# A change to a kernel

A Trainium2 kernel in raw Bass. Each change is traced through the code before it is run; then its result is given, and at the end why.

## The inputs

From the reference program:

~~~python
D_MODEL = 1024
BATCH = 1
SEQ = 256
DEPTH = 2
ROPE_THETA = 10000.0
EPS = 1e-6
LN_EPS = 1e-5
MLA_H = 8
MLA_NOPE = 64
MLA_ROPE = 32
MLA_V = 64
Q_LORA = 256
KV_LORA = 128
ATTN_BLOCK = 128
GDN_H = 4
GDN_DK = 128
GDN_DV = 128
CONV_W = 4
GDN_CHUNK = 64
ML_H = 4
ML_DK = 64
ML_DV = 128
ML_CHUNK = 64
SWA_H = 8
SWA_KV = 2
SWA_D = 64
WINDOW = 128
N_EXPERTS = 64
N_GROUPS = 8
TOPK_GROUPS = 4
TOP_K = 8
D_EXPERT = 256
D_SHARED = 256
ROUTED_SCALE = 2.5
DISPATCH_BLOCK = 128
DN_ALPHA = (2 * DEPTH) ** 0.25
DN_BETA = (8 * DEPTH) ** -0.25
EV_SIZES = (Q_LORA, KV_LORA + MLA_ROPE, GDN_H * GDN_DK, GDN_H * GDN_DK, GDN_H * GDN_DV, GDN_H, GDN_H, GDN_H * GDN_DV)
OD_SIZES = (ML_H * ML_DK, ML_H * ML_DK, ML_H * ML_DV, ML_H, ML_H, ML_H * ML_DV, SWA_H * SWA_D, SWA_KV * SWA_D, SWA_KV * SWA_D)
EV_IN = sum(EV_SIZES)
OD_IN = sum(OD_SIZES)
EV_MIX = MLA_H * MLA_V + GDN_H * GDN_DV
OD_MIX = ML_H * ML_DV + SWA_H * SWA_D
kernel_name = "hybrid_mla_gdn_mlstm_swa_moe_deepnorm"
~~~

The reference program's inputs, by name, type and shape:

~~~text
x: float32 [1, 256, 1024]
positions: int32 [1, 256]
ev_w_in: float32 [1, 1024, 2472]
mla_q_norm: float32 [1, 256]
mla_w_qb: float32 [1, 256, 768]
mla_kv_norm: float32 [1, 128]
mla_w_kvb: float32 [1, 128, 1024]
gdn_conv: float32 [1, 4, 1536]
gdn_a_log: float32 [1, 4]
gdn_dt_bias: float32 [1, 4]
gdn_norm: float32 [1, 128]
ev_w_out: float32 [1, 1024, 1024]
od_w_in: float32 [1, 1024, 2312]
mlstm_b_i: float32 [1, 4]
mlstm_b_f: float32 [1, 4]
mlstm_norm: float32 [1, 512]
swa_sinks: float32 [1, 8]
od_w_out: float32 [1, 1024, 1024]
ln1_g: float32 [2, 1024]
ln1_b: float32 [2, 1024]
router_w: float32 [2, 1024, 64]
router_b: float32 [2, 64]
moe_w_gate: float32 [2, 64, 1024, 256]
moe_w_up: float32 [2, 64, 1024, 256]
moe_w_down: float32 [2, 64, 256, 1024]
shared_w_gate: float32 [2, 1024, 256]
shared_w_up: float32 [2, 1024, 256]
shared_w_down: float32 [2, 256, 1024]
ln2_g: float32 [2, 1024]
ln2_b: float32 [2, 1024]
~~~

## The kernel

This version passes the check below. Parts that the changes do not touch are left out, as marked.

~~~python
from contextlib import ExitStack
import numpy as np
import concourse.bass as bass
from concourse import mybir
F32 = mybir.dt.float32
BF16 = mybir.dt.bfloat16
F32R = mybir.dt.float32r
I32 = mybir.dt.int32
ALU = mybir.AluOpType
ACT = mybir.ActivationFunctionType
AX = mybir.AxisListType
P = 128
D = 1024
S = 256
NT = S // P
KD = D // P
BANK = 512
N_EXP = 64
GROUPS = 8
GROUP = N_EXP // GROUPS
TOP_GROUPS = 4
TOP_K = 8
FE = 256
KF = FE // P
# ... lines 25 to 30 stand in the diff
RMS_EPS = 1e-6
NEG = -1e30
OFF_GROUP = -3.0e38
TAKEN = -3.3e38
MLA_H, MLA_N, MLA_R, MLA_V = 8, 64, 32, 64
# ... lines 36 to 39 left out
LH, LK, LV = 4, 64, 128
WH, WKV, WD = 8, 2, 64
ROPE_THETA = 10000.0
def named(**parts):
    return type("Parts", (), parts)
# ... lines 45 to 51 left out
class Chain:
    def __init__(self, eng, sem):
        self.eng, self.sem, self.n = eng, sem, 0
    def __call__(self, instruction):
        self.n += 1
        instruction.then_inc(self.sem, 1)
        self.eng.wait_ge(self.sem, self.n)
def over(ap, axis, n):
    v = ap.unsqueeze(axis)
    shape = list(v.shape)
    shape[axis] = n
    return v.to_broadcast(shape)
def persistent(ctx, nc):
    def sb(name, shape, dt=F32):
        return ctx.enter_context(nc.sbuf_tensor(name, shape, dt))
# ... lines 67 to 85 left out
    k.ident = sb("identity", [P, P])
    k.ident_bf = sb("identity_bf", [P, P], BF16)
    k.ones = sb("ones", [P, P])
    k.ones_bf = sb("ones_bf", [P, P], BF16)
    k.before_bf = sb("before_bf", [P, P], BF16)
    k.slot_no = sb("slot_no", [P, SLOTS])
    k.earlier8 = sb("earlier8", [P, GROUPS, GROUPS])
    k.pass_no = sb("pass_no", [MAX_OVER, 1])
    k.psum = ctx.enter_context(nc.psum_tensor("psum", [P, 8, BANK], F32))
    k.over_dram = nc.dram_tensor("overflow_table", [MAX_OVER, 4], I32, kind="Internal").ap()
# ... lines 96 to 143 left out
def layer_norm_vector(nc, dve, step, s, k, w, mix_ready, together):
    def statistics(t):
        for half in range(2):
# ... lines 147 to 151 left out
        nc.vector.bn_aggr(w.meanvar[:, t, :], w.bn[:, t, :, :]).then_inc(s.variance, 1)
# ... lines 153 to 156 left out
    def finish(t):
        dve.wait_ge(s.centred, t + 1)
        step(nc.vector.tensor_tensor(w.resid[:, t, :], w.resid[:, t, :], k.ln[:, 0, :], ALU.mult))
        nc.vector.tensor_tensor(k.x[:, t, :], w.resid[:, t, :], k.ln[:, 1, :], ALU.add).then_inc(s.normed, 1)
# ... lines 161 to 166 left out
def layer_norm_scalar(nc, act, s, w):
    nc.scalar.activation(w.early[:], w.ln_eps[:], ACT.Sqrt)
    for t in range(NT):
# ... lines 170 to 173 left out
        nc.scalar.activation(w.resid[:, t, :], w.resid[:, t, :], ACT.Identity, scale=w.rstd[:, t:t + 1],
                             bias=w.shift[:, t:t + 1]).then_inc(s.centred, 1)
def layer_norm_gpsimd(nc, pool, s, k, w):
    pool.wait_ge(s.centred, 1)
# ... lines 178 to 185 stand in the diff
        for c in range(2):
            for t in range(NT):
                last = nc.tensor.transpose(k.psum[:, b, c * S + t * P:c * S + (t + 1) * P],
                                           k.x[:, t, 2 * b + c:D:KD], k.ident[:])
# ... lines 190 to 195 left out
def expert_semaphores(ctx, nc, layer):
    return semaphores(ctx, nc, f"experts{layer}", "router gu0 gu1 dn0 dn1")
def load_up(sp, k, d, layer, slot, e, sem):
    sp.dma_start(k.w_up[slot][:, 0:1].rearrange("p a k f -> p a (k f)"),
                 d.moe_w_gate[layer, bass.ds(e, 1)].rearrange("e (p k) f -> p e (k f)", k=KD)).then_inc(sem, 16)
    sp.dma_start(k.w_up[slot][:, 1:2].rearrange("p a k f -> p a (k f)"),
                 d.moe_w_up[layer, bass.ds(e, 1)].rearrange("e (p k) f -> p e (k f)", k=KD)).then_inc(sem, 16)
def load_down(sp, k, d, layer, slot, e, sem):
    sp.dma_start(k.w_down[slot][:], d.moe_w_down[layer, bass.ds(e, 1)].rearrange("e (j p) n -> p (e j) n", p=P)).then_inc(sem, 16)
def load_early_experts(sp, k, d, layer, x, places_0_1_free):
    sp.dma_start(k.router_w[:], d.router_w[layer].rearrange("(p k) e -> p k e", k=KD)).then_inc(x.router, 16)
    sp.dma_start(k.router_b[:], d.router_b[layer:layer + 1].to_broadcast([P, N_EXP])).then_inc(x.router, 16)
    for e in range(2):
        places_0_1_free(e)
        load_up(sp, k, d, layer, e, e, x.gu0)
    for e in range(2):
        load_down(sp, k, d, layer, e, e, x.dn0)
def moe_layer(nc, k, d, layer, x, out=None, fetch_next=None):
    ctx = ExitStack()
# ... lines 215 to 240 stand in the diff
    score = sb("score", [P, NT, N_EXP])
    biased = sb("biased", [P, NT, N_EXP])
    top8 = sb("top8", [P, NT * GROUPS, 8])
    gscore = sb("group_score", [P, NT, GROUPS])
# ... lines 245 to 249 left out
    best8 = sb("best8", [P, NT, 8])
    taken = sb("taken", [P, NT, N_EXP])
    sel = sb("sel", [P, NT, N_EXP])
    sel_bf = sb("sel_bf", [P, NT, N_EXP], BF16)
# ... lines 254 to 260 stand in the diff
    shT = sb("shared_hT", [P, NT, KF, P])
    count = sb("expert_tokens", [MAX_OVER, N_EXP])
    c1 = sb("over_64", [MAX_OVER, N_EXP])
    c2 = sb("over_128", [MAX_OVER, N_EXP])
    c3 = sb("extra_before", [MAX_OVER, N_EXP])
    table = sb("table", [MAX_OVER, 4])
    table_i = sb("table_i", [MAX_OVER, 4], I32)
    back_i = sb("back_i", [P, MAX_OVER, 4], I32)
    back = sb("back", [P, MAX_OVER, 4])
    shifted = sb("shifted", [P, NT, 2])
# ... lines 271 to 308 stand in the diff
    def pe_down(slots, half, bank):
        for j in range(KF):
            for e in range(2):
                last = nc.tensor.matmul(k.psum[e * SLOTS:(e + 1) * SLOTS, bank, :], hT[:, j * P + e * SLOTS:j * P + (e + 1) * SLOTS],
                                        k.w_down[slots[e]][:, j, half * BANK:(half + 1) * BANK],
                                        start=j == 0, stop=j == KF - 1)
        return last
    def flat(ap):
        return ap.rearrange("p a b -> p (a b)")
    gu, dn = [x.gu0, x.gu1], [x.dn0, x.dn1]
    with nc.Block(no_gpsimd_drain=True) as block:
        @block.sync
        def _(sp):
            sp.dma_start(shared_w[:, 0], d.shared_w_gate[layer].rearrange("(p k) f -> p k f", k=KD)).then_inc(s.shared_w, 16)
            sp.dma_start(shared_w[:, 1], d.shared_w_up[layer].rearrange("(p k) f -> p k f", k=KD)).then_inc(s.shared_w, 16)
            sp.dma_start(shared_wd, d.shared_w_down[layer].rearrange("(j p) n -> p j n", p=P)).then_inc(s.shared_w, 16)
# ... lines 325 to 327 left out
            for i, src in enumerate((d.ln2_g, d.ln2_b)):
                sp.dma_start(k.ln[:, i, :], src[layer:layer + 1].to_broadcast([P, D])).then_inc(s.tables, 16)
            def refill_up(p, i, par):
                sp.wait_ge(s.up, p - 1)
# ... lines 332 to 349 left out
            with sp.If(n_over > 0):
                sp.wait_ge(s.combined, PAIRS)
                with sp.Fori(0, (n_over + 1) // 2) as i:
                    experts = [sp.value_load(k.over_dram[bass.ds(2 * i + j, 1), 0:1], min_val=0,
# ... lines 354 to 366 left out
        def _(pe):
# ... lines 368 to 379 left out
            pe.wait_ge(s.score_T, 1)
# ... lines 381 to 383 left out
            last.then_inc(s.score_T_psum, 1)
# ... lines 385 to 387 left out
            for t in range(NT):
                nc.tensor.matmul(k.psum[:, 4, t * N_EXP:(t + 1) * N_EXP], k.before_bf[:], sel_bf[:, t, :],
                                 start=True, stop=t == 0)
                if t:
                    nc.tensor.matmul(k.psum[:, 4, t * N_EXP:(t + 1) * N_EXP], k.ones_bf[:], sel_bf[:, 0, :],
                                     start=False, stop=True)
            for t in range(NT):
                last = nc.tensor.matmul(k.psum[0:MAX_OVER, 4, 2 * N_EXP:3 * N_EXP], k.ones_bf[:, 0:MAX_OVER],
                                        sel_bf[:, t, :], start=t == 0, stop=t == NT - 1)
            last.then_inc(s.places, 1)
# ... lines 398 to 442 stand in the diff
            pair(1, 0, 1, second=True)
# ... lines 444 to 450 stand in the diff
                for j in range(KF):
                    last = nc.tensor.transpose(up_ps[:, (t * KF + j) * P:(t * KF + j + 1) * P],
                                               sh[:, t, j * P:(j + 1) * P], k.ident[:])
            last.then_inc(s.shared_hT_psum, 1)
# ... lines 455 to 468 left out
            pe.wait_ge(s.low_a, PAIRS)
            pe.wait_ge(s.low_b, PAIRS)
            with pe.If(n_over < 1):
                for t in range(NT):
                    for half in range(2):
                        pe_combine(1, t, (half,)).then_inc(s.y_ready, 1)
            with pe.If(n_over > 0):
                for t in range(NT):
                    pe_combine(1, t).then_inc(s.combined, 1)
# ... lines 478 to 492 stand in the diff
                    pe.wait_ge(s.v_low, 2 * i + 2)
                    pe_combine(0, 0)
                    pe_combine(0, 1).then_inc(s.v_combined, 1)
                nc.tensor.transpose(k.psum[:, 6, 0:P], k.ident[:], k.ident[:]).then_inc(s.y_ready, 2 * NT)
        @block.scalar
        def _(act):
            transpose_x_scalar(nc, act, s, k)
            act.wait_ge(s.logits, 1)
            nc.scalar.activation(score_T[:], k.psum[0:N_EXP, 4, 0:S], ACT.Sigmoid).then_inc(s.score_T, 1)
            act.wait_ge(s.score_T_psum, 1)
            nc.scalar.copy(flat(score[:]), k.psum[:, 4, S:S + NT * N_EXP]).then_inc(s.scores, 1)
# ... lines 504 to 545 stand in the diff
            act.wait_ge(s.eps, 1)
            layer_norm_scalar(nc, act, s, w)
# ... lines 548 to 560 stand in the diff
                pair(2 * i, 0)
                pair(2 * i + 1, 1)
            pool.wait_ge(s.tables, 32)
            layer_norm_gpsimd(nc, pool, s, k, w)
        @block.vector
# ... lines 566 to 576 stand in the diff
                                        ALU.mult).then_inc(s.shared_h, 1)
            dve.wait_ge(s.scores, 1)
            dve.wait_ge(x.router, 32)
            step(nc.vector.tensor_tensor(biased[:], score[:], over(k.router_b[:], 1, NT), ALU.add))
# ... lines 581 to 585 left out
            other, own = over(gscore[:], 2, GROUPS), over(gscore[:], 3, GROUPS)
# ... lines 587 to 600 left out
            nc.vector.tensor_copy(sel_bf[:], sel[:]).then_inc(s.selected, 1)
            dve.wait_ge(s.places, 1)
            for t in range(NT):
                step(nc.vector.scalar_tensor_tensor(place[:, t, :], k.psum[:, 4, t * N_EXP:(t + 1) * N_EXP], 1.0,
# ... lines 605 to 630 stand in the diff
            step(nc.vector.tensor_tensor(c1[:], c1[:], c2[:], ALU.add))
            step(nc.vector.tensor_tensor(c1[:], c1[:], c3[:], ALU.add))
            step(nc.vector.memset(c2[:], 0.0))
            step(nc.vector.tensor_tensor_scan(c3[:], c1[:], c2[:], 0.0, ALU.add, ALU.add))
            step(nc.vector.tensor_copy(table[:, 2:3], c3[:, N_EXP - 1:N_EXP]))
# ... lines 636 to 638 left out
            step(nc.vector.tensor_reduce(table[:, 1:2], c1[:], AX.X, ALU.add))
            step(nc.vector.tensor_tensor(table[:, 1:2], k.pass_no[:, 0:1], table[:, 1:2], ALU.subtract))
            step(nc.vector.tensor_scalar(table[:, 1:2], table[:, 1:2], 1.0, float(SLOTS), ALU.add, ALU.mult))
            step(nc.vector.tensor_scalar(table[:, 3:4], table[:, 0:1], N_EXP - 0.5, 4.0 * S, ALU.is_gt, ALU.mult))
# ... lines 643 to 649 stand in the diff
                                               ALU.mult).then_inc(s.h, 1)
# ... lines 651 to 679 stand in the diff
                nc.vector.tensor_copy(back[:], back_i[:]).then_inc(s.v_back, 1)
                dve.wait_ge(s.v_back, 1)
                dve.wait_ge(s.combined, PAIRS + 1)
                slot = over(k.slot_no[:], 1, NT)
                with dve.Fori(0, (n_over + 1) // 2) as i:
                    experts = [dve.value_load(k.over_dram[bass.ds(2 * i + j, 1), 0:1], min_val=0,
                                              max_val=N_EXP - 1) for j in range(2)]
                    dve.wait_ge(s.v_combined, i + 1)
                    for j, e in enumerate(experts):
                        nc.vector.tensor_scalar(shifted[:, :, j], place[:, :, bass.ds(e, 1)].rearrange("p t o -> p (t o)"),
# ... lines 690 to 704 stand in the diff
                                                   ALU.mult).then_inc(s.v_h, 1)
                    dve.wait_ge(s.v_high, 2 * i + 2)
                    nc.vector.tensor_tensor(low[:, 0:BANK], k.psum[:, 4, :], high[:, 0:BANK], ALU.subtract).then_inc(s.v_low, 1)
                    nc.vector.tensor_tensor(low[:, BANK:], turn_ps, high[:, BANK:], ALU.subtract).then_inc(s.v_low, 1)
# ... lines 709 to 711 left out
def flat(ap):
    return ap.rearrange("p a b -> p (a b)")
# ... lines 714 to 728 left out
    for kk in range(KD):
        last = nc.tensor.matmul(place, w[:, kk, (c % GH) * P:(c % GH + 1) * P], k.xT[:, kk, :],
                                start=kk == 0, stop=kk == KD - 1)
# ... lines 732 to 735 left out
        last = nc.vector.scalar_tensor_tensor(y, raw[:, i:i + S], e.cols[:, i * G_CHUNKS + c:i * G_CHUNKS + c + 1],
                                              y, ALU.mult, ALU.add)
# ... lines 738 to 740 left out
def even_first_loads(sp, k, d, first):
    win = d.ev_w_in[0].rearrange("(p k) n -> p k n", k=KD)
    sp.dma_start(k.x[:], d.x.rearrange("b (t p) n -> p (b t) n", p=P)).then_inc(first.x, 16)
    w0 = columns_of(k, 0)
    sp.dma_start(w0[:, :, 0:EV_LAT], win[:, :, 0:EV_LAT]).then_inc(first.w0, 16)
    sp.dma_start(w0[:, :, EV_LAT:EV_LAT + 2 * GH], win[:, :, EV_GATES:EV_Z]).then_inc(first.w0, 16)
def even_project(nc, k, d, e, first):
# ... lines 748 to 750 left out
    def sb(name, shape, dt=F32):
        return ctx.enter_context(nc.sbuf_tensor(f"evp_{name}", shape, dt))
# ... lines 753 to 762 left out
    with nc.Block(no_gpsimd_drain=True) as block:
        @block.sync
        def _(sp):
# ... lines 766 to 770 left out
            for i, sem in enumerate((s.w1, s.w2, k.s_gv_w)):
                sp.dma_start(columns_of(k, 1 + i), win[:, :, EV_G + i * GH * GD:EV_G + (i + 1) * GH * GD]).then_inc(sem, 16)
# ... lines 773 to 787 left out
        def _(pe):
            pe.wait_ge(first.x, 16)
# ... lines 790 to 792 left out
            nc.tensor.transpose(k.psum[:, 4, 0:nr], rows[:, :], k.ident[0:nr, 0:nr]).then_inc(s.rows_T, 1)
            pe.wait_ge(first.w0, 32)
# ... lines 795 to 807 left out
        def _(act):
            transpose_x_scalar(nc, act, s, k)
            act.wait_ge(s.rows_T, 1)
            nc.scalar.copy(e.cols[:], k.psum[:, 4, 0:n_conv + 3]).then_inc(s.rows, 1)
            for t in range(NT):
                act.wait_ge(s.lat_psum, t + 1)
                nc.scalar.copy(e.lat[:, t, :], k.psum[:, 5 + t, 0:EV_LAT + 2 * GH]).then_inc(s.lat, 1)
            act.wait_ge(s.angle, 2)
            nc.scalar.activation(flat(k.sin[:]), flat(ang[:]), ACT.Sin).then_inc(s.sines, 1)
            nc.scalar.activation(flat(k.cos[:]), flat(turns[:]), ACT.Sin, bias=k.eps[:, 1:2], scale=-1.0).then_inc(s.sines, 1)
            for c in range(QK_CHUNKS):
                act.wait_ge(s.g_psum, c + 1)
                nc.scalar.copy(raw[:, c, PAD:], k.psum[:, c % 4, 0:S]).then_inc(s.tap, 1)
# ... lines 821 to 851 left out
def attention_tensor(nc, pe, s, k, a, meanwhile=None):
    for t in range(NT):
# ... lines 854 to 865 left out
        for half in range(2):
# ... lines 867 to 873 left out
            last.then_inc(s.turned, 1)
        for half in range(2):
# ... lines 876 to 884 left out
def attention_scalar(nc, act, s, k, a, meanwhile=None):
    for t in range(NT):
# ... lines 887 to 896 left out
        for half in range(2):
            act.wait_ge(s.turned, 2 * t + half + 1)
            if t:
                act.wait_ge(s.done, half + 1)
            for kt in range(t + 1):
                nc.scalar.copy(a.pT[:, half, kt, :], k.psum[:, 2 * half + kt, :]).then_inc(s.pT, 1)
def attention_vector(nc, dve, step, s, k, a, meanwhile=None):
    for t in range(NT):
        keys = (t + 1) * P
        for b in range(4):
            dve.wait_ge(s.scores, 4 * t + b + 1)
            if t:
                dve.wait_ge(s.turned, 2)
            nc.vector.tensor_tensor(a.pr[:, 2 * b:2 * b + 2, 0:keys],
                                    k.psum[:, 4 + b, :].rearrange("p (h c) -> p h c", h=2)[:, :, 0:keys],
                                    over(a.mask[:, 2 * P - keys:], 1, 2), ALU.add).then_inc(s.masked, 1)
# ... lines 913 to 916 left out
        else:
            step(nc.vector.scalar_tensor_tensor(a.mx[:], a.mx[:], a.scale, a.sinks[:], ALU.mult, ALU.max))
            nc.vector.tensor_scalar(a.nb[:], a.mx[:], -1.0, None, ALU.mult).then_inc(s.max, 1)
            nc.vector.tensor_tensor(a.sunk[:], a.sinks[:], a.mx[:], ALU.subtract).then_inc(s.sunk, 1)
        for half in range(2):
# ... lines 922 to 932 left out
        for half in range(2):
# ... lines 934 to 946 left out
def even_latent_attention(nc, k, d, e):
# ... lines 948 to 950 left out
    def sb(name, shape, dt=F32):
        return ctx.enter_context(nc.sbuf_tensor(f"mla_{name}", shape, dt))
# ... lines 953 to 981 left out
    with nc.Block(no_gpsimd_drain=True) as block:
        @block.sync
        def _(sp):
            for i, src in enumerate((d.ln1_g, d.ln1_b)):
                sp.dma_start(k.ln[:, i, :], src[0:1].to_broadcast([P, D])).then_inc(k.s_out_w, 16)
# ... lines 987 to 995 left out
        def _(act):
            def take_chunk(c):
                act.wait_ge(s.gv_psum, c + 1)
                nc.scalar.copy(raw[:, c, PAD:], k.psum[:, 4 + c % 2, 0:S]).then_inc(s.tap, 1)
# ... lines 1000 to 1015 left out
            for t in range(NT):
# ... lines 1017 to 1021 left out
                for half in range(2):
                    bank = (6 if t == 0 else 0) + half
                    both = k.psum[:, bank, :].rearrange("p (h c) -> p h c", c=MLA_N + MLA_V)
                    nc.scalar.copy(kc[:, t, 4 * half:4 * half + 4, 0:MLA_N], both[:, :, 0:MLA_N]).then_inc(s.kv_sb, 1)
                    nc.scalar.copy(v[:, t, 4 * half:4 * half + 4, :], both[:, :, MLA_N:]).then_inc(s.kv_sb, 1)
            for b in range(4):
                act.wait_ge(s.qT_psum, b + 1)
                nc.scalar.copy(qT[:, 2 * b:2 * b + 2, :].rearrange("p h c -> p (h c)"), k.psum[0:QK, b, :]).then_inc(s.qT, 1)
            def meanwhile(t):
                if t == 0:
                    act.wait_ge(s.z0_psum, 1)
                    nc.scalar.copy(e.z[:, 0, :], k.psum[:, 1, :]).then_inc(s.z0, 1)
# ... lines 1034 to 1143 left out
def even_delta_net(nc, k, d, e, x):
    ctx = ExitStack()
    s = semaphores(ctx, nc, "gdn", "z_psum z vec mag exp_mag one_more log_u beta_exp gates wide cum_psum cum exps cumrow decay_in decay "
# ... lines 1147 to 1149 left out
    def sb(name, shape, dt=F32):
        return ctx.enter_context(nc.sbuf_tensor(f"gdn_{name}", shape, dt))
# ... lines 1152 to 1174 left out
    bank = lambda b: k.psum[:, b, :]
# ... lines 1176 to 1179 left out
    with nc.Block(no_gpsimd_drain=True) as block:
# ... lines 1181 to 1184 left out
        def _(pe):
# ... lines 1186 to 1194 left out
            pe.wait_ge(s.gates, 1)
# ... lines 1196 to 1235 left out
            def turn(t, b, m):
# ... lines 1237 to 1317 left out
        def _(act):
# ... lines 1319 to 1322 left out
            for i in range(6):
                act.wait_ge(s.nat_psum, i + 1)
                nc.scalar.copy((q, kk_, v)[i // 2][:, i % 2, :], bank(2 + i)).then_inc(s.nat, 1)
# ... lines 1326 to 1479 left out
        last = nc.tensor.matmul(k.psum[:, 2 * t + half, :], k.mixT[:, c, t * P:(t + 1) * P], columns_of(k, 2 + half)[:, c, :],
                                start=begin and c == chunks[0], stop=True, skip_group_check=True)
# ... lines 1482 to 1507 left out
    def sb(name, shape, dt=F32):
        return ctx.enter_context(nc.sbuf_tensor(f"ev_{name}", shape, dt))
# ... lines 1510 to 1529 left out
    def sb(name, shape, dt=F32):
        return ctx.enter_context(nc.sbuf_tensor(f"od_{name}", shape, dt))
# ... lines 1532 to 1560 left out
        for kk in range(KD):
# ... lines 1562 to 1564 left out
def odd_project(nc, k, d, e, first):
# ... lines 1566 to 1568 left out
    def sb(name, shape, dt=F32):
        return ctx.enter_context(nc.sbuf_tensor(f"odp_{name}", shape, dt))
# ... lines 1571 to 1576 left out
    with nc.Block(no_gpsimd_drain=True) as block:
# ... lines 1578 to 1621 left out
        def _(act):
# ... lines 1623 to 1635 left out
            for h in range(LH):
                part = slice((h % 2) * LK, (h % 2 + 1) * LK)
                nc.scalar.mul(e.mkT[part, h, :], k.psum[part, 6, (h // 2) * S:(h // 2 + 1) * S], float(LK ** -0.5)).then_inc(s.mkT, 1)
        @block.vector
        def _(dve):
# ... lines 1641 to 1652 left out
            step(nc.vector.tensor_tensor(e.rows["rest"][:], raw_i[:], run[:], ALU.subtract))
            half = WD // 2
            own = slice(MLA_R // 2, None)
# ... lines 1656 to 1666 left out
def odd_memory(nc, k, e):
# ... lines 1668 to 1670 left out
    def sb(name, shape, dt=F32):
        return ctx.enter_context(nc.sbuf_tensor(f"mem_{name}", shape, dt))
# ... lines 1673 to 1687 left out
    with nc.Block(no_gpsimd_drain=True) as block:
        @block.tensor
        def _(pe):
# ... lines 1691 to 1704 left out
            for t in range(NT):
                for h in range(H):
                    place = k.psum[:, 4 + 2 * t + h // 2, (h % 2) * (LV + 1):(h % 2 + 1) * (LV + 1)]
                    for kt in range(t + 1):
                        first = S if kt else t * P
# ... lines 1710 to 1741 left out
        def _(dve):
# ... lines 1743 to 1748 left out
            for h in range(H):
                for t in range(NT):
                    place = slice(S, S + P) if t else slice(0, P)
# ... lines 1752 to 1780 left out
    def sb(name, shape, dt=F32):
        return ctx.enter_context(nc.sbuf_tensor(f"win_{name}", shape, dt))
# ... lines 1783 to 1889 left out
~~~

## The check

Each version is built for the chip and then run in the instruction-level simulator with its race detector on. The run must end, and the outputs must be finite and agree with the reference within bounds. A version can fail by a data race, a semaphore race, a deadlock, NaN or inf, wrong values, a read of memory that it has not written, or a refusal by the build. The simulator fills memory that was never written with NaN and refuses most reads of bytes that still belong to an earlier tile. The race detector takes semaphore waits and drains, with what follows from them, as order. Queue order serves between TensorE's matmuls and transposes, except in the row-tile case below; on another engine it does not order a compute instruction's write after an earlier compute instruction's read, whatever the distance. It also counts as data races, when nothing orders them, two engines on one PSUM bank and 32-partition quadrant, reads included; two matmuls from different row tiles of one tiling mode into one bank and quadrant; and two Pool instructions in which different Q7 cores both read or both write the same 16 partitions, the cores being counted from each operand's start partition. A wait on an engine's compute instruction covers its earlier compute instructions. Most reads of SBUF or PSUM bytes last written under another tensor's name are refused, padding included.

## Change 1, to the kernel above

~~~diff
--- before.py
+++ after.py
@@ -25,6 +25,7 @@
 SLOTS = 64
 PAIRS = N_EXP // 2
 MAX_OVER = 32
+RESID_OFFSET = 221120
 ROUTED_SCALE = 2.5
 ALPHA = float(4 ** 0.25)
 LN_EPS = 1e-5
@@ -178,8 +179,8 @@
     nc.gpsimd.tensor_tensor(w.resid[:, 0, :], w.resid[:, 0, :], k.ln[:, 0, :], ALU.mult).then_inc(s.gained, 1)
     pool.wait_ge(s.gained, 1)
     nc.gpsimd.tensor_tensor(k.x[:, 0, :], w.resid[:, 0, :], k.ln[:, 1, :], ALU.add).then_inc(s.normed_first, 1)
-def layer_norm_tiles(sb):
-    return dict(resid=sb("resid", [P, NT, D]), bn=sb("bn", [P, NT, 2, 6]), meanvar=sb("meanvar", [P, NT, 2]),
+def layer_norm_tiles(sb, resid=None):
+    return dict(resid=resid if resid is not None else sb("resid", [P, NT, D]), bn=sb("bn", [P, NT, 2, 6]), meanvar=sb("meanvar", [P, NT, 2]),
                 root=sb("root", [P, NT]), rstd=sb("rstd", [P, NT]), shift=sb("shift", [P, NT]), ln_eps=sb("ln_eps", [P, 1]), early=sb("early", [P, 1]))
 def transpose_x_tensor(nc, pe, s, k):
     for b in range(KD // 2):
@@ -215,26 +216,29 @@
     names = ("tables shared_w xT_psum xT dve pool parts logits scores selected places routed table_sb table_dram "
              "table_back shared_up shared_h shared_silu shared_hT_psum shared_hT "
              "match pair_gates slot_gates gates_read silu h up gather_a gather_b xsel_a xsel_b turned turned_sb "
-             "gate_parts high_a high_b low_a low_b score_T score_T_psum "
+             "gates matchT match_turned high_a high_b low_a low_b score_T score_T_psum "
              "down_a down_b combined "
-             "v_back v_load v_shifted v_match v_silu v_h v_up v_gather v_xsel_a v_xsel_b v_turned v_turned_sb v_down v_high v_low v_gates_read "
+             "v_back v_load v_shifted v_match v_silu v_h v_up v_gather_a v_gather_b v_xsel_a v_xsel_b v_turned v_turned_sb v_down v_high v_low v_gates_read "
              "v_combined y_ready variance root rstd centred gained normed normed_first stored eps")
     s = semaphores(ctx, nc, f"moe{layer}", names)
     def sb(name, shape, dt=F32):
         return ctx.enter_context(nc.sbuf_tensor(f"moe{layer}_{name}", shape, dt))
-    w = named(**layer_norm_tiles(sb))
-    part = [sb(f"x_part{i}", [P, NT, D], BF16) for i in range(3)]
-    rest = w.resid
-    match = [sb(f"match{i}", [P, NT, 2, SLOTS], BF16) for i in range(2)]
-    pair_gates = [sb(f"pair_gates{i}", [P, NT, 2, 3], BF16) for i in range(2)]
-    xsel = sb("x_selected", [P, KD, P])
+    def at_top(name, dt):
+        return nc.alloc_sbuf_tensor_at(f"moe{layer}_{name}", [P, NT, D], dt, offset=RESID_OFFSET)
+    w = named(**layer_norm_tiles(sb, at_top("resid", F32)))
+    x_high = sb("x_high", [P, NT, D], F32R)
+    x_low = at_top("x_low", F32R)
+    match = sb("match", [P, NT, 4, SLOTS], F32R)
+    pair_gates = [sb(f"pair_gates{i}", [P, NT, 2, 1]) for i in range(2)]
+    gate_match = match[:].bitcast(F32)
+    xsel = sb("x_selected", [P, KD, 4 * SLOTS])
     shared_w = sb("shared_weights", [P, 2, KD, FE])
     shared_wd = k.mixT[:].rearrange("p (j c) t -> p j (c t)", j=KF)
     silu = sb("silu", [P, FE])
     h = sb("h", [P, FE])
     slot_gate = sb("slot_gate", [P, 1])
     hT = sb("hT", [P, KF * P])
-    matchT = [sb(f"matchT{i}", [P, S], F32R) for i in range(2)]
+    matchT = sb("matchT", [P, 2, S], F32R)
     high = sb("out_high", [P, D], F32R)
     low = sb("out_low", [P, D], F32R)
     score_T = sb("score_T", [N_EXP, S])
@@ -254,7 +258,6 @@
     gsum = sb("gsum", [P, NT])
     ginv = sb("ginv", [P, NT])
     gate = sb("gate", [P, NT, N_EXP])
-    gate_part = sb("gate_parts", [P, NT, N_EXP, 3], BF16)
     place = sb("place", [P, NT, N_EXP])
     sh = sb("shared_h", [P, NT, FE])
     ssilu = sb("shared_silu", [P, NT, FE])
@@ -271,38 +274,44 @@
     up_ps, turn_ps = k.psum[:, 6, :], k.psum[:, 7, :]
     def up_view(slot, kk):
         return k.w_up[slot][:, :, kk, :]
-    def pe_up(slots):
+    def pe_up(slots, par):
         for kk in range(KD):
             for e in range(2):
-                last = nc.tensor.matmul(k.psum[e * SLOTS:(e + 1) * SLOTS, 6, :], xsel[:, kk, e * SLOTS:(e + 1) * SLOTS],
+                own = (2 * par + e) * SLOTS
+                last = nc.tensor.matmul(k.psum[e * SLOTS:(e + 1) * SLOTS, 6, :], xsel[:, kk, own:own + SLOTS],
                                         up_view(slots[e], kk), start=kk == 0, stop=kk == KD - 1)
         return last
-    def pe_gather(bank, m):
-        for c in range(4):
-            kk = 4 * (bank - 4) + c
-            for i in range(3):
+    def pe_gather(half, sem_a, sem_b, experts=4):
+        n = experts * SLOTS
+        for b, sem in enumerate((sem_a, sem_b)):
+            for c in range(2):
+                kk = 4 * half + 2 * b + c
                 for t in range(NT):
-                    last = nc.tensor.matmul(k.psum[:, bank, c * P:(c + 1) * P], part[i][:, t, kk:D:KD],
-                                            m[:, t, :, :].rearrange("p e s -> p (e s)"),
-                                            start=i == 0 and t == 0, stop=i == 2 and t == NT - 1)
-        return last
-    def pe_slot_gates(m, g):
+                    for part in (x_high, x_low):
+                        last = nc.tensor.matmul(k.psum[:, 4 + b, c * 4 * SLOTS:c * 4 * SLOTS + n], part[:, t, kk:D:KD],
+                                                match[:, t, 0:experts, :].rearrange("p e s -> p (e s)"),
+                                                start=t == 0 and part is x_high, stop=t == NT - 1 and part is x_low)
+            last.then_inc(sem, 1)
+    def pe_slot_gates(par, g):
         for e in range(2):
             for t in range(NT):
-                last = nc.tensor.matmul(k.psum[e * SLOTS:(e + 1) * SLOTS, 7, 0:3], m[:, t, e, :], g[:, t, e, :],
+                last = nc.tensor.matmul(k.psum[e * SLOTS:(e + 1) * SLOTS, 7, 0:1], gate_match[:, t, 2 * par + e, :], g[:, t, e, :],
                                         start=t == 0, stop=t == NT - 1)
         return last
-    def pe_turn(m):
+    def pe_turn():
         for j in range(KF):
-            nc.tensor.transpose(turn_ps[:, j * P:(j + 1) * P], h[:, j * P:(j + 1) * P], k.ident[:])
-        for t in range(NT):
-            last = nc.tensor.matmul(turn_ps[:, FE + t * P:FE + (t + 1) * P],
-                                    m[:, t, :, :].rearrange("p e s -> p (e s)"), k.ident_bf[:], start=True, stop=True)
+            last = nc.tensor.transpose(turn_ps[:, j * P:(j + 1) * P], h[:, j * P:(j + 1) * P], k.ident[:])
+        return last
+    def pe_turn_match(pairs=2):
+        for i in range(pairs):
+            for t in range(NT):
+                last = nc.tensor.transpose(k.psum[:, 5, i * S + t * P:i * S + (t + 1) * P],
+                                           gate_match[:, t, 2 * i:2 * i + 2, :].rearrange("p e s -> p (e s)"), k.ident[:])
         return last
     def pe_combine(par, t, halves=(0, 1), begin=False):
         for half in halves:
             for o in (high, low):
-                last = nc.tensor.matmul(k.psum[:, 2 * t + half, :], matchT[par][:, t * P:(t + 1) * P],
+                last = nc.tensor.matmul(k.psum[:, 2 * t + half, :], matchT[:, par, t * P:(t + 1) * P],
                                         o[:, half * BANK:(half + 1) * BANK], start=begin and o is high, stop=True,
                                         skip_group_check=True)
         return last
@@ -398,45 +407,52 @@
             pe.wait_ge(s.parts, 1)
             pe.wait_ge(s.routed, 1)
             pe.wait_ge(s.match, 1)
-            pe_gather(4, match[0]).then_inc(s.gather_a, 1)
-            pe_gather(5, match[0]).then_inc(s.gather_b, 1)
+            pe_gather(0, s.gather_a, s.gather_b)
             pe.wait_ge(s.pair_gates, 1)
-            pe_slot_gates(match[0], pair_gates[0]).then_inc(s.slot_gates, 1)
+            pe_slot_gates(0, pair_gates[0]).then_inc(s.slot_gates, 1)
+            pe.wait_ge(s.xsel_a, 1)
+            pe.wait_ge(s.xsel_b, 1)
+            pe_gather(1, s.gather_a, s.gather_b)
             def pair(p, turn, par, first=False, second=False, final=False):
                 slots = (2 * par, 2 * par + 1)
-                pe.wait_ge(s.xsel_a, p + 1)
-                pe.wait_ge(s.xsel_b, p + 1)
+                pe.wait_ge(s.xsel_a, 2 * turn + 2)
+                pe.wait_ge(s.xsel_b, 2 * turn + 2)
                 pe.wait_ge(gu[par], 64 * (turn + 1))
                 if first:
                     pe.wait_ge(s.shared_h, 1)
                 else:
                     pe.wait_ge(s.h, p)
-                pe_up(slots).then_inc(s.up, 1)
+                pe_up(slots, par).then_inc(s.up, 1)
+                if not first:
+                    pe.wait_ge(s.low_a, p)
+                    pe.wait_ge(s.low_b, p)
                 if not final:
-                    pe.wait_ge(s.match, p + 2)
+                    if par == 1:
+                        pe.wait_ge(s.match, turn + 2)
                     pe.wait_ge(s.pair_gates, p + 2)
-                    if not first:
-                        pe.wait_ge(s.low_b, p)
                     pe.wait_ge(s.gates_read, p + 1)
-                    pe_slot_gates(match[1 - par], pair_gates[1 - par]).then_inc(s.slot_gates, 1)
-                    if not first:
-                        pe.wait_ge(s.low_a, p)
-                    pe_gather(4, match[1 - par]).then_inc(s.gather_a, 1)
-                    pe_gather(5, match[1 - par]).then_inc(s.gather_b, 1)
+                    pe_slot_gates(1 - par, pair_gates[1 - par]).then_inc(s.slot_gates, 1)
+                    if par == 1:
+                        pe_gather(0, s.gather_a, s.gather_b)
+                if not first:
+                    pe.wait_ge(s.matchT, turn + par)
+                    pe_combine(1 - par, 0, begin=second)
+                if par == 1 and not final:
+                    pe.wait_ge(s.xsel_a, 2 * turn + 3)
+                    pe.wait_ge(s.xsel_b, 2 * turn + 3)
+                    pe_gather(1, s.gather_a, s.gather_b)
+                pe.wait_ge(s.h, p + 1)
+                if not final:
                     pe.wait_ge(s.gates_read, p + 2)
-                else:
-                    pe.wait_ge(s.low_b, p)
-                pe.wait_ge(s.h, p + 1)
-                pe_turn(match[par]).then_inc(s.turned, 1)
+                pe_turn().then_inc(s.turned, 1)
                 if not first:
-                    pe_combine(1 - par, 0, begin=second)
                     pe_combine(1 - par, 1, begin=second).then_inc(s.combined, 1)
-                pe.wait_ge(s.turned_sb, 2 * p + 2)
+                if par == 0:
+                    pe_turn_match().then_inc(s.match_turned, 1)
+                pe.wait_ge(s.turned_sb, p + 1)
                 pe.wait_ge(dn[par], 32 * (turn + 1))
-                if not final:
-                    pe.wait_ge(s.xsel_a, p + 2)
-                else:
-                    pe.wait_ge(s.low_a, p)
+                if par == 1 and not final:
+                    pe.wait_ge(s.xsel_a, 2 * turn + 4)
                 pe_down(slots, 0, 4).then_inc(s.down_a, 1)
                 pe_down(slots, 1, 7).then_inc(s.down_b, 1)
             pair(0, 0, 0, first=True)
@@ -444,7 +460,7 @@
             with pe.Fori(1, PAIRS // 4) as i:
                 pair(2 * i, i, 0)
                 pair(2 * i + 1, i, 1)
-            pe.wait_ge(s.xsel_b, PAIRS // 2 + 1)
+            pe.wait_ge(s.xsel_b, PAIRS // 2 + 2)
             shared_up(1, range(KD)).then_inc(s.shared_up, 1)
             pe.wait_ge(s.shared_h, NT)
             for t in range(NT):
@@ -478,15 +494,18 @@
                 nc.tensor.transpose(k.psum[:, 6, 0:P], k.ident[:], k.ident[:]).then_inc(s.v_combined, 1)
                 with pe.Fori(0, (n_over + 1) // 2) as i:
                     pe.wait_ge(s.v_match, 2 * i + 2)
-                    pe_slot_gates(match[0], pair_gates[0])
-                    pe_gather(4, match[0])
-                    pe_gather(5, match[0]).then_inc(s.v_gather, 1)
-                    pe.wait_ge(s.v_xsel_a, i + 1)
-                    pe.wait_ge(s.v_xsel_b, i + 1)
+                    pe_slot_gates(0, pair_gates[0])
+                    pe_gather(0, s.v_gather_a, s.v_gather_b, experts=2)
+                    pe.wait_ge(s.v_xsel_a, 2 * i + 1)
+                    pe.wait_ge(s.v_xsel_b, 2 * i + 1)
+                    pe_gather(1, s.v_gather_a, s.v_gather_b, experts=2)
+                    pe.wait_ge(s.v_xsel_a, 2 * i + 2)
+                    pe.wait_ge(s.v_xsel_b, 2 * i + 2)
                     pe.wait_ge(s.v_load, 96 * i + 96)
-                    pe_up((2, 3)).then_inc(s.v_up, 1)
+                    pe_up((2, 3), 0).then_inc(s.v_up, 1)
                     pe.wait_ge(s.v_h, i + 1)
-                    pe_turn(match[0]).then_inc(s.v_turned, 1)
+                    pe_turn()
+                    pe_turn_match(1).then_inc(s.v_turned, 1)
                     pe.wait_ge(s.v_turned_sb, 2 * i + 2)
                     pe_down((2, 3), 0, 4)
                     pe_down((2, 3), 1, 7).then_inc(s.v_down, 1)
@@ -504,42 +523,48 @@
             def shared_silu(t):
                 act.wait_ge(s.shared_up, t + 1)
                 nc.scalar.activation(ssilu[:, t, :], k.psum[:, (6, 5)[t], 0:FE], ACT.Silu).then_inc(s.shared_silu, 1)
+            def take_selected(half, count):
+                act.wait_ge(s.gather_a, count)
+                nc.scalar.copy(flat(xsel[:, 4 * half:4 * half + 2, :]), k.psum[:, 4, :]).then_inc(s.xsel_a, 1)
             shared_silu(0)
-            act.wait_ge(s.gather_a, 1)
-            nc.scalar.copy(flat(xsel[:, 0:4, :]), k.psum[:, 4, :]).then_inc(s.xsel_a, 1)
-            def pair(p, par, final=False):
+            take_selected(0, 1)
+            take_selected(1, 2)
+            def pair(p, turn, par, final=False):
                 act.wait_ge(s.up, p + 1)
                 nc.scalar.activation(silu[:], up_ps[:, 0:FE], ACT.Silu).then_inc(s.silu, 1)
-                if not final:
-                    act.wait_ge(s.gather_a, p + 2)
-                    nc.scalar.copy(flat(xsel[:, 0:4, :]), k.psum[:, 4, :]).then_inc(s.xsel_a, 1)
+                if par == 1 and not final:
+                    take_selected(0, 2 * turn + 3)
+                    take_selected(1, 2 * turn + 4)
                 act.wait_ge(s.turned, p + 1)
                 nc.scalar.copy(hT[:], turn_ps[:, 0:FE]).then_inc(s.turned_sb, 1)
-                nc.scalar.copy(matchT[par][:], turn_ps[:, FE:]).then_inc(s.turned_sb, 1)
+                if par == 0:
+                    act.wait_ge(s.match_turned, turn + 1)
+                    nc.scalar.copy(flat(matchT[:]), k.psum[:, 5, :]).then_inc(s.matchT, 1)
                 act.wait_ge(s.down_a, p + 1)
                 nc.scalar.copy(high[:, 0:BANK], k.psum[:, 4, :]).then_inc(s.high_a, 1)
                 act.wait_ge(s.down_b, p + 1)
                 nc.scalar.copy(high[:, BANK:], turn_ps).then_inc(s.high_b, 1)
             with act.Fori(0, PAIRS // 4) as i:
-                pair(2 * i, 0)
-                pair(2 * i + 1, 1)
+                pair(2 * i, i, 0)
+                pair(2 * i + 1, i, 1)
             shared_silu(1)
             with act.Fori(PAIRS // 4, PAIRS // 2 - 1) as i:
-                pair(2 * i, 0)
-                pair(2 * i + 1, 1)
-            pair(PAIRS - 2, 0)
-            pair(PAIRS - 1, 1, final=True)
+                pair(2 * i, i, 0)
+                pair(2 * i + 1, i, 1)
+            pair(PAIRS - 2, PAIRS // 2 - 1, 0)
+            pair(PAIRS - 1, PAIRS // 2 - 1, 1, final=True)
             act.wait_ge(s.table_back, 16)
             n_over = act.value_load(k.over_dram[0:1, 2:3], min_val=0, max_val=MAX_OVER)
             with act.If(n_over > 0):
                 with act.Fori(0, (n_over + 1) // 2) as i:
-                    act.wait_ge(s.v_gather, i + 1)
-                    nc.scalar.copy(flat(xsel[:, 0:4, :]), k.psum[:, 4, :]).then_inc(s.v_xsel_a, 1)
+                    for half in range(2):
+                        act.wait_ge(s.v_gather_a, 2 * i + half + 1)
+                        nc.scalar.copy(flat(xsel[:, 4 * half:4 * half + 2, :]), k.psum[:, 4, :]).then_inc(s.v_xsel_a, 1)
                     act.wait_ge(s.v_up, i + 1)
                     nc.scalar.activation(silu[:], up_ps[:, 0:FE], ACT.Silu).then_inc(s.v_silu, 1)
                     act.wait_ge(s.v_turned, i + 1)
                     nc.scalar.copy(hT[:], turn_ps[:, 0:FE]).then_inc(s.v_turned_sb, 1)
-                    nc.scalar.copy(matchT[0][:], turn_ps[:, FE:]).then_inc(s.v_turned_sb, 1)
+                    nc.scalar.copy(matchT[:, 0, :], k.psum[:, 5, 0:S]).then_inc(s.v_turned_sb, 1)
                     act.wait_ge(s.v_down, i + 1)
                     nc.scalar.copy(high[:, 0:BANK], k.psum[:, 4, :]).then_inc(s.v_high, 1)
                     nc.scalar.copy(high[:, BANK:], turn_ps).then_inc(s.v_high, 1)
@@ -548,13 +573,12 @@
         @block.gpsimd
         def _(pool):
             def gates_of(p, par):
-                nc.gpsimd.tensor_tensor(pair_gates[par][:], gate_part[:, :, bass.ds(2 * p, 2), :], ones3, ALU.mult
-                                        ).then_inc(s.pair_gates, 1)
+                nc.gpsimd.tensor_copy(pair_gates[par][:].rearrange("p t e o -> p t (e o)"),
+                                      gate[:, :, bass.ds(2 * p, 2)]).then_inc(s.pair_gates, 1)
             def pair(p, par):
                 pool.wait_ge(s.slot_gates, p + 1)
                 gates_of(p + 2, par)
-            ones3 = over(over(k.ones_bf[:, 0:3], 1, 2), 1, NT)
-            pool.wait_ge(s.gate_parts, 1)
+            pool.wait_ge(s.gates, 1)
             gates_of(0, 0)
             gates_of(1, 1)
             with pool.Fori(0, PAIRS // 2 - 1) as i:
@@ -566,11 +590,8 @@
         def _(dve):
             step = Chain(dve, s.dve)
             nc.vector.memset(w.ln_eps[:], LN_EPS).then_inc(s.eps, 1)
-            step(nc.vector.tensor_copy(part[0][:], k.x[:]))
-            step(nc.vector.tensor_tensor(rest[:], k.x[:], part[0][:], ALU.subtract))
-            step(nc.vector.tensor_copy(part[1][:], rest[:]))
-            step(nc.vector.tensor_tensor(rest[:], rest[:], part[1][:], ALU.subtract))
-            nc.vector.tensor_copy(part[2][:], rest[:]).then_inc(s.parts, 1)
+            step(nc.vector.tensor_copy(x_high[:], k.x[:]))
+            nc.vector.tensor_tensor(x_low[:], k.x[:], x_high[:], ALU.subtract).then_inc(s.parts, 1)
             def shared_h(t):
                 dve.wait_ge(s.shared_silu, t + 1)
                 nc.vector.tensor_tensor(sh[:, t, :], ssilu[:, t, :], k.psum[:, (6, 5)[t], FE:2 * FE],
@@ -605,26 +626,25 @@
                                                     sel[:, t, :], ALU.add, ALU.mult))
             step(nc.vector.tensor_copy(count[:], k.psum[0:MAX_OVER, 4, 2 * N_EXP:3 * N_EXP]))
             nc.vector.engine_nop().then_inc(s.routed, 1)
-            def match_matrix(p, par):
-                slot = over(over(k.slot_no[:], 1, 2), 1, NT)
-                nc.vector.tensor_tensor(match[par][:], slot, over(place[:, :, bass.ds(2 * p, 2)], 3, SLOTS),
+            def match_matrix(q):
+                slot = over(over(k.slot_no[:], 1, 4), 1, NT)
+                nc.vector.tensor_tensor(match[:], slot, over(place[:, :, bass.ds(4 * q, 4)], 3, SLOTS),
                                         ALU.is_equal).then_inc(s.match, 1)
-            match_matrix(0, 0)
-            match_matrix(1, 1)
+            def take_selected(half, count):
+                dve.wait_ge(s.gather_b, count)
+                nc.vector.tensor_copy(flat(xsel[:, 4 * half + 2:4 * half + 4, :]), k.psum[:, 5, :]).then_inc(s.xsel_b, 1)
+            match_matrix(0)
             step(nc.vector.tensor_tensor(gate[:], score[:], sel[:], ALU.mult))
             step(nc.vector.tensor_reduce(gsum[:], gate[:], AX.X, ALU.add))
             step(nc.vector.reciprocal(ginv[:], gsum[:]))
             for t in range(NT):
-                step(nc.vector.tensor_scalar(gate[:, t, :], gate[:, t, :], ginv[:, t:t + 1], ROUTED_SCALE, ALU.mult, ALU.mult))
-            step(nc.vector.tensor_copy(gate_part[:, :, :, 0], gate[:]))
-            step(nc.vector.tensor_tensor(gate[:], gate[:], gate_part[:, :, :, 0], ALU.subtract))
-            step(nc.vector.tensor_copy(gate_part[:, :, :, 1], gate[:]))
-            nc.vector.tensor_tensor(gate_part[:, :, :, 2], gate[:], gate_part[:, :, :, 1], ALU.subtract).then_inc(s.gate_parts, 1)
+                last = nc.vector.tensor_scalar(gate[:, t, :], gate[:, t, :], ginv[:, t:t + 1], ROUTED_SCALE, ALU.mult, ALU.mult)
+            last.then_inc(s.gates, 1)
             shared_h(0)
-            dve.wait_ge(s.gather_b, 1)
-            nc.vector.tensor_copy(flat(xsel[:, 4:8, :]), k.psum[:, 5, :]).then_inc(s.xsel_b, 1)
+            take_selected(0, 1)
+            take_selected(1, 2)
             dve.wait_ge(s.slot_gates, 1)
-            nc.vector.tensor_reduce(slot_gate[:], k.psum[:, 7, 0:3], AX.X, ALU.add).then_inc(s.gates_read, 1)
+            nc.vector.tensor_copy(slot_gate[:], k.psum[:, 7, 0:1]).then_inc(s.gates_read, 1)
             step(nc.vector.tensor_scalar(c1[:], count[:], SLOTS + 0.5, None, ALU.is_gt))
             step(nc.vector.tensor_scalar(c2[:], count[:], 2 * SLOTS + 0.5, None, ALU.is_gt))
             step(nc.vector.tensor_scalar(c3[:], count[:], 3 * SLOTS + 0.5, None, ALU.is_gt))
@@ -643,7 +663,7 @@
             step(nc.vector.tensor_tensor(table[:, 1:2], table[:, 1:2], table[:, 3:4], ALU.add))
             step(nc.vector.tensor_scalar(table[:, 0:1], table[:, 0:1], N_EXP - 1.0, None, ALU.min))
             nc.vector.tensor_copy(table_i[:], table[:]).then_inc(s.table_sb, 1)
-            def pair(p, par, final=False, last_match=False):
+            def pair(p, turn, par, final=False, last_match=False):
                 dve.wait_ge(s.silu, p + 1)
                 dve.wait_ge(s.gates_read, p + 1)
                 nc.vector.scalar_tensor_tensor(h[:], silu[:], slot_gate[:, 0:1], up_ps[:, FE:2 * FE], ALU.mult,
@@ -651,29 +671,28 @@
                 if not final:
                     dve.wait_ge(s.slot_gates, p + 2)
                     dve.wait_ge(s.h, p + 1)
-                    nc.vector.tensor_reduce(slot_gate[:], k.psum[:, 7, 0:3], AX.X, ALU.add).then_inc(s.gates_read, 1)
-                    dve.wait_ge(s.gather_b, p + 2)
-                    nc.vector.tensor_copy(flat(xsel[:, 4:8, :]), k.psum[:, 5, :]).then_inc(s.xsel_b, 1)
-                if not last_match:
-                    dve.wait_ge(s.turned, p + 1)
-                    match_matrix(p + 2, par)
+                    nc.vector.tensor_copy(slot_gate[:], k.psum[:, 7, 0:1]).then_inc(s.gates_read, 1)
+                    if par == 1:
+                        take_selected(0, 2 * turn + 3)
+                        take_selected(1, 2 * turn + 4)
+                if par == 0 and not last_match:
+                    dve.wait_ge(s.match_turned, turn + 1)
+                    match_matrix(turn + 1)
                 dve.wait_ge(s.high_a, p + 1)
                 nc.vector.tensor_tensor(low[:, 0:BANK], k.psum[:, 4, :], high[:, 0:BANK], ALU.subtract).then_inc(s.low_a, 1)
                 dve.wait_ge(s.high_b, p + 1)
                 nc.vector.tensor_tensor(low[:, BANK:], turn_ps, high[:, BANK:], ALU.subtract).then_inc(s.low_b, 1)
-            pair(0, 0)
-            pair(1, 1)
-            with dve.Fori(1, PAIRS // 4) as i:
-                pair(2 * i, 0)
-                pair(2 * i + 1, 1)
+            with dve.Fori(0, PAIRS // 4) as i:
+                pair(2 * i, i, 0)
+                pair(2 * i + 1, i, 1)
             shared_h(1)
             dve.wait_ge(s.shared_hT_psum, 1)
             nc.vector.tensor_copy(shT[:].rearrange("p t j c -> p (t j c)"), up_ps).then_inc(s.shared_hT, 1)
             with dve.Fori(PAIRS // 4, PAIRS // 2 - 1) as i:
-                pair(2 * i, 0)
-                pair(2 * i + 1, 1)
-            pair(PAIRS - 2, 0, last_match=True)
-            pair(PAIRS - 1, 1, final=True, last_match=True)
+                pair(2 * i, i, 0)
+                pair(2 * i + 1, i, 1)
+            pair(PAIRS - 2, PAIRS // 2 - 1, 0, last_match=True)
+            pair(PAIRS - 1, PAIRS // 2 - 1, 1, final=True)
             dve.wait_ge(s.table_back, 16)
             n_over = dve.value_load(k.over_dram[0:1, 2:3], min_val=0, max_val=MAX_OVER)
             with dve.If(n_over > 0):
@@ -690,15 +709,15 @@
                                                 back[:, bass.ds(2 * i + j, 1), 1], None, ALU.subtract
                                                 ).then_inc(s.v_shifted, 1)
                         dve.wait_ge(s.v_shifted, 4 * i + 2 * j + 1)
-                        nc.vector.tensor_tensor(match[0][:, :, j, :], slot, over(shifted[:, :, j], 2, SLOTS),
+                        nc.vector.tensor_tensor(match[:, :, j, :], slot, over(shifted[:, :, j], 2, SLOTS),
                                                 ALU.is_equal).then_inc(s.v_shifted, 1)
                         dve.wait_ge(s.v_shifted, 4 * i + 2 * j + 2)
-                        nc.vector.tensor_tensor(pair_gates[0][:, :, j, :],
-                                                gate_part[:, :, bass.ds(e, 1), :].rearrange("p t o c -> p t (o c)"),
-                                                over(k.ones_bf[:, 0:3], 1, NT), ALU.mult).then_inc(s.v_match, 1)
-                    dve.wait_ge(s.v_gather, i + 1)
-                    nc.vector.tensor_reduce(slot_gate[:], k.psum[:, 7, 0:3], AX.X, ALU.add).then_inc(s.v_gates_read, 1)
-                    nc.vector.tensor_copy(flat(xsel[:, 4:8, :]), k.psum[:, 5, :]).then_inc(s.v_xsel_b, 1)
+                        nc.vector.tensor_copy(pair_gates[0][:, :, j, :], gate[:, :, bass.ds(e, 1)]).then_inc(s.v_match, 1)
+                    for half in range(2):
+                        dve.wait_ge(s.v_gather_b, 2 * i + half + 1)
+                        if half == 0:
+                            nc.vector.tensor_copy(slot_gate[:], k.psum[:, 7, 0:1]).then_inc(s.v_gates_read, 1)
+                        nc.vector.tensor_copy(flat(xsel[:, 4 * half + 2:4 * half + 4, :]), k.psum[:, 5, :]).then_inc(s.v_xsel_b, 1)
                     dve.wait_ge(s.v_silu, i + 1)
                     dve.wait_ge(s.v_gates_read, i + 1)
                     nc.vector.scalar_tensor_tensor(h[:], silu[:], slot_gate[:, 0:1], up_ps[:, FE:2 * FE], ALU.mult,
~~~

### Trace

1. Hunks in order.
- `RESID_OFFSET = 221120` is new.
- `layer_norm_tiles` can take `resid` from the caller.
- The MoE tiles change. `x_high` and `x_low` (F32R) replace three bf16 parts, and `at_top` puts `resid` and `x_low` on one address. `match` holds four experts, `xsel` is [P, 8, 256], and `matchT` becomes one tile.
- `gate_part` goes, and `pair_gates` becomes one fp32 column.
- PE helpers: the gather runs in halves over banks 4 and 5, the slot gates take one column of bank 7, and the match transposes go to bank 5.
- The PE, ACT and DVE pair bodies are recounted by `turn`, and the overflow pass is recounted by halves.

2. Can the fixed tile fit? `resid` is 2·1024·4 = 8192 bytes, and 221120 + 8192 = 229312, below 224 KiB = 229376. The Trainium skill's SBUF page says about 208 KiB is usable after the software descriptor scratch, so this address could lie in that scratch. Loads in the printed lines are issued from `sp`, and a ring matters only to GpSimd DMAs; none is printed. Heap growth here: −12288 + 8192 for the parts, −8192 for `resid`, +1024 for `match`, +4096 for `xsel`, −768 for `gate_part`, and smaller savings in `pair_gates`. The heap shrinks by about 7.9 KB. The total cannot be formed from the printed lines, so whether it stays under 221120 remains a small risk.

3. Do `x_low` and `resid` collide? `x_low` is written by `nc.vector.tensor_tensor(x_low[:], k.x[:], x_high[:], ...)` before any gather, so its bytes carry its own name. `finish` reads `resid`; the lines that first write it (147 to 151) are left out. The last reads of `x_low` are PE gathers, all ahead of the `y_ready` increments on the PE queue. If the layer norm starts from `y_ready`, those reads are covered. The printed names support that, since `mix_ready` is passed into it.

4. Are the new operands legal? `x_high`, `x_low` and `match` are produced by DVE into F32R tiles, and both gather operands are F32R. `gate_match` is an fp32 view paired with fp32 `pair_gates` and fp32 `k.ident`, writing fp32 PSUM. Each gather output is 256 columns, and two of them fill one 2 KiB bank. Group c=0 ends before c=1 clears the bank's bits, so no sum is lost. Pool copies only SBUF tiles, with both sides [P, 2, 2].

5. Does the selected data land right? The gather has kk = 4·half + 2·b + c. For half 1, bank 4 carries kk 4,5 and bank 5 carries 6,7. ACT writes `xsel[:, 4 * half:4 * half + 2]` and DVE writes the next two. `pe_up` takes `own = (2 * par + e) * SLOTS`, matching expert 4q + 2par + e from `bass.ds(4 * q, 4)`. The indices agree.

6. Counts of the gather. The prologue gives gather_a and gather_b values 1 and 2, and turn t at par 1 adds 2t+3 and 2t+4. ACT and DVE wait for exactly those. Pair 0 waits xsel 2 and pair 1 also waits 2. At turn 0, par 1, PE issues gather(0) (3), waits xsel 3, and issues gather(1) (4). Pair 2 then waits 4. At turn 7 the count reaches 18, and `PAIRS // 2 + 2` is 18. The last gather is at turn 14, count 32, and pairs 30 and 31 wait 32. These close.

7. Could gather(0) at par 1 overwrite bank 5 while ACT still copies `matchT`? PE waits `s.matchT` only after that gather. Before it, however, stands `pe.wait_ge(s.low_a, p)` with p = 2·turn+1. That `low_a` comes from DVE after `high_a` of pair 2·turn, and ACT issues that `high_a` copy after the `matchT` copy. A wait on an engine's compute instruction covers its earlier compute instructions, so the copy is finished. The same wait frees bank 4 from the subtraction. DVE's old bank 5 read is covered by the xsel_b wait at the start of the pair.

8. Could `match` be overwritten too soon? DVE rewrites it after `s.match_turned` ≥ turn+1. Its readers besides `pe_turn_match` itself are both gather halves, slot gates for 2·turn, and slot gates for 2·turn+1 (issued in the par 0 pair). All precede `pe_turn_match` in the PE queue. `match` counts 1 and then turn+2; PE at turn 14 waits 16, which `match_matrix(15)` gives. `last_match` drops the one for turn 16.

9. Could `matchT` be replaced before its last combine? At par 0 of turn t, PE runs combine(1, 0) and combine(1, 1) before `pe_turn_match`, and ACT copies only after `match_turned`. The waits `turn + par` are: turn 0, par 1 needs 1; turn 1, par 0 needs 1; turn 15, par 1 needs 16. The tail's combine(1) uses that sixteenth copy.

10. Bank 7. Slot gates for p+1 follow low_b ≥ p and gates_read ≥ p+1. `pe_turn` follows gates_read ≥ p+2, or, in the final pair, h ≥ p+1, which DVE issues after its own gates_read wait. `pe_down(..., 1, 7)` follows turned_sb ≥ p+1, now one per pair as ACT increments it. `pe_down` into bank 4 at par 1 waits xsel_a 2·turn+4, and low_a has already been taken.

11. `xsel`, `hT`, `high` and `low`. ACT overwrites `xsel` only after a gather issued behind the `pe_up` of par 1, and DVE likewise by gather_b. `hT` is rewritten after `turned`, behind the previous downs. `high` waits down_a, behind both combines. `low` follows high_a.

12. Is there a cycle? At par 1: PE does up; ACT does silu; DVE does h, needs slot_gates p+2, which PE issues before gather(0), then takes the halves. PE needs match turn+2, which DVE issues in par 0 before its low subtractions, and that needs only match_turned. At par 0, ACT copies `hT`, then waits match_turned, which PE issues before waiting turned_sb. Each wait looks back to work already released. Pool makes 2 + 30 = 32 gates, and PE's largest wait is 32.

13. The gate chain drops its step on the t=0 scale, but the increment sits on the later DVE instruction and a wait covers both. The later DVE read of `gate` follows through Pool, PE and slot_gates.

14. Overflow. With experts=2, columns 128 to 255 and 384 to 511 of banks 4 and 5 are stale, yet were written by earlier matmuls or transposes and are finite. `pe_up((2, 3), 0)` reads only the first 128 slots. v_gather and v_xsel count 2i+1 and 2i+2 on each side. `pe_turn_match(1)` follows xsel_b 2i+2, and one v_turned covers both transposes. v_combined guards the rewrite of `match`.

15. Is precision enough? The 0/1 match is exact, and two F32R pieces of x replace three bf16 ones. Gates are carried in fp32, so the difference should be tiny.

16. Weighing: no unordered pair, no wrong count and no cycle was found. The riskiest access is gather(0) into bank 5 against ACT's `matchT` copy, closed by `pe.wait_ge(s.low_a, p)`. The residual risk is the fixed address near the top of SBUF, whose neighbours are not printed. The forecast is a pass.

Verdict before the run: it passes the check (chance of passing: 77 in 100).

### Result

The version passed the check. It also gave the right result on a Trainium2 chip.

## Why change 1 passed

A near version failed with a data race:

~~~text
PsumBankConflict: PSUM bank conflict (core 0): PE WRITE(psum) and the earlier DVE READ(psum) both use PSUM bank 5, partitions 0-31, and nothing orders them: the earlier instruction is DVE instruction #429 and engine PE is only synchronized with DVE instructions through #428.
Prior Instruction I-3201 : DVE TensorCopy wait:S[moe0_gather_b]>=R[DVE_tmp_3198] out=[dt.float32@moe0_x_selected_set+1536:[[2048, 128], [1, 512]]] in=[dt.float32@psum_set+2560:[[4096, 128], [1, 512]]]  update:S[moe0_xsel_b]++1
[cut]
~~~

From that version to this one:

~~~diff
--- before.py
+++ after.py
@@ -461,5 +461,5 @@
                 pair(2 * i, i, 0)
                 pair(2 * i + 1, i, 1)
-            pe.wait_ge(s.matchT, PAIRS // 4)
+            pe.wait_ge(s.xsel_b, PAIRS // 2 + 2)
             shared_up(1, range(KD)).then_inc(s.shared_up, 1)
             pe.wait_ge(s.shared_h, NT)
~~~

The riskiest place is `shared_up(1, range(KD))` between the two PE loops. Its result goes to bank 5, as `k.psum[:, (6, 5)[t], 0:FE]` shows for t = 1. The last trip of the first loop has turn 7, and there `pe_gather(1, ...)` fills bank 5 for the eighteenth time. DVE then reads it in `take_selected(1, 2 * turn + 4)`, the eighteenth `xsel_b` increment. `pe.wait_ge(s.xsel_b, PAIRS // 2 + 2)` asks for 18, so that read is complete before PE writes.

The near version waited on `matchT` at 8. That count marks ACT's copy of bank 5, and PE had already waited for 8 at turn 7, par 1 (`turn + par`), so it ordered nothing new. The message names a DVE TensorCopy from bank 5 to `x_selected` at +1536, which is 6 · 256, hence `xsel[:, 6:8]`: the second half. PE was ordered only through DVE #428, likely the first-half copy, since PE waits for `xsel_b` 17 before that gather. The PE write is unnamed; `shared_up` is likely.

The deciding rule, from the message and the skill's PSUM page: a TensorE write and a VectorE read of one bank and quadrant need an order. Inside the loops the next pair's `xsel_b` wait gives it.

The trace in hindsight. Step 6 decided it: it counted 18 at turn 7 and matched it to `PAIRS // 2 + 2`, though it did not say that this wait guards bank 5 against `shared_up`; step 16 ranked the `matchT` copy as riskier. Steps 2 and 3 rested on left-out lines, for the space total and for the first write of `resid`. The pass settles both for the checker, and the chip run gave the right result with the fixed address.

To carry over. When a gather is split into halves and another engine's copy also reads its bank, recount each wait that frees the bank for a write outside the loop, and check that it covers the last reader rather than only another engine's earlier copy.
